# A change to a kernel

A Trainium2 kernel in Tile for eight cores. Each change is traced through the code before it is run; then its result is given, and at the end why.

## The inputs

From the reference program:

~~~python
D_MODEL = 1024
BATCH = 1
SEQ = 1024
DEPTH = 1
N_BRANCHES = 4
MIX_W = D_MODEL // 4
N_GROUPS = 4
GROUP_W = MIX_W // N_GROUPS
POOL_WINDOWS = (2, 4, 8, 16)
SHORT_CONV_K = 3
CONFORMER_CONV_K = 31
CHUNK = 128
COL_POOL = 0
COL_SCONV = MIX_W
COL_CONF = 4 * MIX_W
COL_GMLP = 6 * MIX_W
COL_GATE = 8 * MIX_W
IN_COLS = COL_GATE + N_BRANCHES * D_MODEL
MEM_LEN = 256
N_XA_HEADS = 4
XA_HEAD_DIM = D_MODEL // N_XA_HEADS
N_EXPERTS = 16
N_EXPERT_GROUPS = 4
EXPERTS_PER_GROUP = N_EXPERTS // N_EXPERT_GROUPS
GROUP_SCORE_TOPK = 2
TOP_K = 2
D_EXPERT = D_MODEL // 4
ALPHA = (2 * DEPTH) ** 0.25
BETA = (8 * DEPTH) ** -0.25
LN_EPS = 1e-5
kernel_name = 'hybrid_gated_pool_conv_gmlp_xattn_grouped_moe'
~~~

The reference program's inputs, by name, type and shape, before any split over the cores:

~~~text
x: bfloat16 [1, 1024, 1024]
mem: bfloat16 [1, 256, 1024]
w_in: bfloat16 [1, 1024, 6144]
b_gate: bfloat16 [1, 4096]
pool_w: bfloat16 [1, 4, 64, 64]
pool_scale: bfloat16 [1, 256]
sc_conv_w: bfloat16 [1, 3, 256]
cf_conv_w: bfloat16 [1, 31, 256]
cf_ln_g: bfloat16 [1, 256]
cf_ln_b: bfloat16 [1, 256]
gm_ln_g: bfloat16 [1, 256]
gm_ln_b: bfloat16 [1, 256]
gm_ws: bfloat16 [1, 4, 128, 128]
gm_bs: bfloat16 [1, 4, 128]
w_branch: bfloat16 [1, 4, 256, 1024]
w_out: bfloat16 [1, 1024, 1024]
ln1_g: bfloat16 [1, 1024]
ln1_b: bfloat16 [1, 1024]
xa_wq: bfloat16 [1, 1024, 1024]
xa_wkv: bfloat16 [1, 1024, 2048]
xa_wo: bfloat16 [1, 1024, 1024]
ln2_g: bfloat16 [1, 1024]
ln2_b: bfloat16 [1, 1024]
router_w: bfloat16 [1024, 16]
router_b: bfloat16 [16]
moe_w_gu: bfloat16 [1, 16, 1024, 512]
moe_w_down: bfloat16 [1, 16, 256, 1024]
ln3_g: bfloat16 [1, 1024]
ln3_b: bfloat16 [1, 1024]
~~~

## The kernel

This version passes the check below. Parts that the changes do not touch are left out, as marked.

~~~python
import numpy as np
from contextlib import ExitStack
import concourse.bass as bass
from concourse import mybir
from concourse.libnrt import PhysicalAddress, get_dma_mask_from_physical, logical_to_physical_core_id
from concourse.kernels.custom_comms.operand import DstId, remote_transfer
from concourse.replica_groups import get_hbm_peer
F32 = mybir.dt.float32
I32 = mybir.dt.int32
BF16 = mybir.dt.bfloat16
ACT = mybir.ActivationFunctionType
ALU = mybir.AluOpType
AX = mybir.AxisListType
POOL = mybir.EngineType.Pool
FB = [mybir.EngineType.PE, mybir.EngineType.DVE, mybir.EngineType.Activation, mybir.EngineType.SP]
NCORES = 8
TOK = 128
D = 1024
HALO = 32
TH = TOK + HALO
TP = TH + TOK
NE = 16
CAP = 48
EPS = 1e-5
ALPHA = 2.0 ** 0.25
A2 = 2.0 * ALPHA
GROUPS = [list(range(8))]
def input_shard_spec():
    return {}
def _tables():
# ... lines 31 to 43 left out
    iota = np.tile(np.arange(CAP, dtype=np.float32) - 128.0, (128, 1))
    low = np.tile(np.tril(np.ones((4, 4), np.float32), -1).reshape(1, 16), (128, 1))
    ident = np.eye(128, dtype=np.float32)
# ... lines 47 to 50 left out
def _phys(lg, slot):
    return logical_to_physical_core_id(lg, slot, trn_type="TRN2")
def kernel(tc, ins, outs):
    nc = tc.nc
    out = outs[0]
    V = nc.vector
# ... lines 57 to 61 left out
    def wview(ap):
        return ap.rearrange("(k p) n -> p k n", p=128)
    def after(dma, dep):
        tc.add_manual_dep(dma.ins, dep.ins.name,
                          mybir.DependencyInfo(mybir.DependencyClass.Sync, mybir.DependencyReason.DATA),
                          reason="load order")
    def pair_send(cc, sem, dst, src):
        for arm in tc.SwitchCoreId([POOL], n=128):
            peer = get_hbm_peer(arm.pa)
            cc.remote_dma_fused([remote_transfer(dst_ids=[DstId(rid=peer.peer_routing_id, pnc=peer.peer_pid)],
                                                 dma_engine_mask=peer.peer_dma_mask, remote_sem=sem.sem, src=src, dst=dst)])
        cc.wait_inc(sem, 16, acquire=[dst])
    pid = nc.sync.partition_id()
    half = nc.sync.snap(pid % 2)
# ... lines 76 to 85 left out
    ):
        def pst(shape, dt=F32):
            return ps.tile(shape, dt, tag="ps", name="ps")
        def pe_warm(n):
            p_ = pst([128, 512])
            for _ in range(n):
                nc.tensor.matmul(p_[:], lhsT=ident, rhs=cst[:, 0:512], start=True, stop=True)
        def pbk(n=512):
            return psb.tile([128, n], F32, tag="pb", name="pb")
# ... lines 95 to 97 left out
        xo = ap.tile([128, D], BF16, name="xo")
        xh = ep.tile([HALO, D], BF16, name="xh")
        xp = ep.tile([128, D], BF16, name="xp")
        per = cp.tile([128, 35], F32, name="per")
        cst = cp.tile([128, 528 + CAP], BF16, name="cst")
        vr1 = cp.tile([68, 128], BF16, name="vr1")
        bgr = cp.tile([16, 128], BF16, name="bgr")
        vr2 = cp.tile([10, 128], BF16, name="vr2")
        vr3 = cp.tile([32, 128], BF16, name="vr3")
        ident, idhi, idlo, tri, iota = (cst[:, 0:128], cst[:, 128:256], cst[:, 256:384], cst[:, 384:512],
                                        cst[:, 512:512 + CAP])
        low = cst[:, 512 + CAP:528 + CAP]
        ws_in = cp.tile([128, 4, 128], BF16, name="ws_in")
        pw_in = cp.tile([128, 2, 64], BF16, name="pw_in")
        gmrow = cp.tile([1, 512], BF16, name="gmrow")
        memt = ep.tile([128, 2, D], BF16, name="memt")
        wk = ep.tile([128, 8, 128], BF16, name="wk")
        wv = ep.tile([128, 8, 128], BF16, name="wv")
        kvw = wview(ins["xa_wkv"][0])
        wout = wp.tile([128, 8, D], BF16, name="wout", tag="wout")
        wq = wp.tile([128, 8, D], BF16, name="wq", tag="wq")
        kv = ap.tile([128, 8, 512], BF16, name="kv")
        brP = ap.tile([128, 4, 2, 128], BF16, name="brP")
        mgR = ap.tile([128, 4, 128], BF16, name="mgR")
        l1b = cp.tile([128, 2, D], BF16, name="l1b")
        wbr = ep.tile([128, 4, 2, 512], BF16, name="wbr")
        def v128(ap_):
            return ap_.rearrange("(r c) -> r c", c=128)
        def load_in(c0, parts=1):
            t = ep.tile([128, 8, 512], BF16, name="w%d" % c0, tag="w%d" % c0)
            n = 8 // parts
            for q in range(parts):
                nc.sync.dma_start(out=t[:, q * n:q * n + n, :], in_=w_in[:, q * n:q * n + n, c0:c0 + 512])
            return t
        def load_gate(b, dep=None):
            t = ep.tile([128, 8, 512], BF16, name="wg%d" % b, tag=("wg0", "wg1", "w1024", "w1536")[b])
            d = nc.sync.dma_start(out=t[:], in_=w_in[:, :, bass.ds(half * 512 + (2048 + b * 1024), 512)])
            if dep is not None:
                after(d, dep)
            return t
        vpos = {"cf": 0, "sc": 62, "bg": 68, "cf_ln_g": 0, "cf_ln_b": 2, "pool_scale": 4, "gm_bs": 6,
                "ln1_g": 10, "ln1_b": 18, "ln2_g": 26, "ln2_b": 34}
        def vcol(nm, i):
            return vc2[:, vpos[nm] + i:vpos[nm] + i + 1]
        def scw(i):
            return vc1[:, 62 + i:63 + i]
        def rstd_of(mv, eps):
            ve = sp.tile([128, 1], F32, tag="ve", name="ve")
            V.tensor_scalar(ve[:], mv[:, 1:2], eps, None, ALU.add)
            rs = sp.tile([128, 1], F32, tag="rs", name="rs")
            nc.gpsimd.tensor_tensor(rs[:], ve[:], mhalf[:], ALU.pow)
            return rs
        cca = ctx.enter_context(ExitStack())
        ordered = ctx.enter_context(ExitStack())
        ordered.enter_context(tc.manual_schedule(engines={mybir.EngineType.PE, mybir.EngineType.DVE,
                                                          mybir.EngineType.Activation, mybir.EngineType.SP}))
# ... lines 154 to 176 left out
        ones1 = cp.tile([1, 128], BF16, name="ones1")
        V.memset(ones1[:], 1.0)
        mhalf = cp.tile([128, 1], F32, name="mhalf")
        V.memset(mhalf[:], -0.5)
        bd = cp.tile([128, 2, 128], BF16, name="bd")
        V.memset(bd[:], 0.0)
        warm = cp.tile([1, 1], F32, name="warm")
# ... lines 184 to 186 left out
        cfb = cp.tile([128, 62], BF16, name="cfb")
        nc.scalar.copy(cfb[:], vps[:, 0:62])
        vc1 = cp.tile([128, 68], F32, name="vc1")
        V.tensor_copy(vc1[:], vps[:])
        xT = ap.tile([128, 8, TP], BF16, name="xT")
# ... lines 192 to 202 left out
        diag = ep.tile([128, 62, 128], BF16, name="diag")
# ... lines 204 to 207 left out
        cc = cca.enter_context(tc.collective(replica_groups=GROUPS, shared_outs=[kv[:], brP[:], mgR[:]], sems=3))
        s_kv, s_br, s_mg = cc.sems
        last_mm = [None]
        def proj2(wt, c, n=TH):
            p_ = pst([128, 2, n])
            for h in range(2):
                for k in range(8):
                    last_mm[0] = nc.tensor.matmul(p_[:, h, :], lhsT=wt[:, k, c + h * 128:c + h * 128 + 128],
                                                  rhs=xT[:, k, TH - n:TH], start=k == 0, stop=k == 7)
            return p_
        pb = proj2(w_cf, 256)
        pa = proj2(w_cf, 0)
        th = ep.tile([128, 2, TH], F32, name="th")
        nc.scalar.activation(th[:], pb[:], ACT.Tanh, scale=0.5)
        z = ep.tile([128, 2, TH], BF16, name="z")
# ... lines 223 to 228 left out
        uv = ep.tile([128, 512], F32, name="uv")
        nc.scalar.activation(uv[:], puv[:], ACT.Gelu_apprx_tanh)
        st2 = sp.tile([128, 6], F32, tag="st", name="st")
        mv2 = sp.tile([128, 2], F32, tag="mv", name="mv")
# ... lines 233 to 242 left out
        gmb = ep.tile([128, 512], F32, name="gmb")
        nc.scalar.copy(gmb[:], pgb[:])
        wsm = ep.tile([128, 4, 128], BF16, name="wsm")
        wsT = ep.tile([128, 4, 128], BF16, name="wsT")
# ... lines 247 to 254 left out
        vc2 = cp.tile([128, 42], F32, name="vc2")
        V.tensor_copy(vc2[:, 0:10], vps2[:])
        halfv = cp.tile([128, 4], F32, name="halfv")
# ... lines 258 to 260 left out
        hbg = cp.tile([128, 16], F32, name="hbg")
        V.tensor_scalar(hbg[:], vps3[:], 0.5, None, ALU.mult)
        vn = ep.tile([128, 256], F32, name="vn")
        vb = ep.tile([128, 256], BF16, name="vb")
# ... lines 265 to 269 left out
        after(nc.sync.dma_start(out=wk[:], in_=kvw[:, :, bass.ds(pid * 128, 128)]), got_s2)
        after(nc.sync.dma_start(out=wv[:], in_=kvw[:, :, bass.ds(pid * 128 + 1024, 128)]), got_s2)
# ... lines 272 to 275 left out
        cg = ep.tile([128, 2, TH], F32, name="cg")
# ... lines 277 to 281 left out
        brT = ep.tile([128, 4, 2, 128], BF16, name="brT")
        st = sp.tile([128, 6], F32, tag="st", name="st")
        mv = sp.tile([128, 2], F32, tag="mv", name="mv")
        V.bn_stats(st[:], pcv[:])
        V.bn_aggr(mv[:], st[:])
        rs = rstd_of(mv, 4.0 * EPS)
        cn = ep.tile([128, 256], BF16, name="cn")
        V.tensor_scalar(cn[:], pcv[:], mv[:, 0:1], rs[:], ALU.subtract, ALU.mult)
        pbg = proj2(w_s2, 0, 128)
        bg = ep.tile([128, 2, 128], F32, name="bg")
# ... lines 292 to 296 left out
        dt_ = ep.tile([128, 256], BF16, name="dt_")
# ... lines 298 to 303 left out
        for h in range(2):
            yh = es.tile([128, 128], F32, tag="yh", name="yh")
            tn = es.tile([128, 128], F32, tag="tn", name="tn")
# ... lines 307 to 315 left out
        cx = ep.tile([128, 2, TH], F32, name="cx")
        V.tensor_tensor(cx[:], cg[:], pxs[:], ALU.mult)
        zp = ep.tile([128, 2, TH], F32, name="zp")
# ... lines 319 to 323 left out
        acc = ep.tile([128, 2, 128], F32, name="acc")
# ... lines 325 to 329 left out
        s2 = ep.tile([128, 2, TH], F32, name="s2")
        s4 = ep.tile([128, 2, TH], F32, name="s4")
        s8 = ep.tile([128, TH], F32, name="s8")
        S = ep.tile([128, 2, 128], F32, name="S")
        pl = ep.tile([128, 2, 128], BF16, name="pl")
# ... lines 335 to 347 left out
        def gate(b, mid=None):
            wg = wgt[b]
            gt = ep.tile([128, 4, 256], F32, name="gt%d" % b)
# ... lines 351 to 364 left out
        macc = [ep.tile([128, 4, 128], F32, name="macc%d" % s) for s in range(2)]
        mgO = ap.tile([128, 4, 128], BF16, name="mgO")
        mgP = ap.tile([128, 4, 128], BF16, name="mgP")
        def term(b, s, j0=0, nj=4):
# ... lines 369 to 378 left out
            else:
                tm = es.tile([128, 4, 128], F32, tag="tm", name="tm")
# ... lines 381 to 393 left out
        memT = ep.tile([128, 8, 256], BF16, name="memT")
# ... lines 395 to 400 left out
        kvs = ep.tile([128, 512], BF16, name="kvs")
# ... lines 402 to 410 left out
        cc.remote_dma_broadcast_einops(kv[:], kvs[:], remote_sem=s_kv, repeat="R p f -> S p R f")
        cc.wait_inc(s_kv, 16, acquire=[kv[:]])
        vps4 = pst([128, 32], BF16)
        nc.tensor.transpose(vps4[:], vr3[:], ident[:32, :32])
        V.tensor_copy(vc2[:, 10:42], vps4[:])
        wov = ins["w_out"][0].rearrange("(k p) n -> p k n", p=128)
        wqv, wov2 = wview(ins["xa_wq"][0]), wview(ins["xa_wo"][0])
        g1 = gate(1)
        after(nc.sync.dma_start(out=wout[:, 0:4, :], in_=wov[:, bass.ds(half * 4, 4), :]), g1)
        after(nc.sync.dma_start(out=wout[:, 4:8, :], in_=wov[:, bass.ds(((pid + 1) % 2) * 4, 4), :]), g1)
        term(0, 0)
        g2 = gate(2)
        after(nc.sync.dma_start(out=wq[:, :, 0:512], in_=wqv[:, :, 0:512]), g2)
        term(0, 1)
        term(1, 0)
        term(1, 1)
        def mid3():
            term(2, 1)
            term(2, 0)
            term(3, 1, 0, 2)
            term(3, 0, 0, 2)
        gate(3, mid3)
        warm2 = cp.tile([1, 1], F32, name="warm2")
        nc.scalar.activation(warm2[:], gts[3][0:1, 3, 0:1], ACT.Exp, scale=0.0)
        term(3, 1, 2, 2)
        term(3, 0, 2, 2)
        pair_send(cc, s_mg, mgR[:], mgP[:])
        cca.close()
        pb1 = [pbk(), pbk()]
        for n in range(2):
            sl = slice(n * 512, (n + 1) * 512)
            nc.tensor.matmul(pb1[n][:], lhsT=idhi, rhs=xo[:, sl], start=True, stop=False)
            nc.tensor.matmul(pb1[n][:], lhsT=idlo, rhs=xo[:, sl], start=False, stop=False)
        for k0 in (0, 2):
            for n in range(2):
                sl = slice(n * 512, (n + 1) * 512)
                for k in range(k0, k0 + 2):
                    own_mg = nc.tensor.matmul(pb1[n][:], lhsT=mgO[:, k, :], rhs=wout[:, k, sl], start=False, stop=False)
        after(nc.sync.dma_start(out=wq[:, :, 512:1024], in_=wqv[:, :, 512:1024]), own_mg)
        for n in range(2):
            sl = slice(n * 512, (n + 1) * 512)
            for k in range(4):
                nc.tensor.matmul(pb1[n][:], lhsT=mgR[:, k, :], rhs=wout[:, 4 + k, sl], start=False, stop=k == 3)
        pe_warm(8)
        early.close()
        lp = ctx.enter_context(tc.sbuf_pool(name="late", bufs=1, reuse_waits="tile"))
        wo = lp.tile([128, 8, D], BF16, name="wo", tag="wo")
        wgu = lp.tile([128, 2, 8, 512], BF16, name="wgu")
        wdn = lp.tile([128, 2, 2, D], BF16, name="wdn")
        rw = lp.tile([128, 8, NE], BF16, name="rw")
        rb = lp.tile([1, NE], BF16, name="rb")
        l2b = lp.tile([128, 2, D], BF16, name="l2b")
        l3b = lp.tile([128, 2, D], BF16, name="l3b")
# ... lines 464 to 469 left out
        nc.sync.dma_start(out=rb[:], in_=ins["router_b"].rearrange("(a n) -> a n", a=1))
        for i, nm in enumerate(("ln2_g", "ln2_b")):
            nc.sync.dma_start(out=l2b[:, i, :], in_=ins[nm][0].partition_broadcast(128))
        for e in range(2):
            nc.sync.dma_start(out=wgu[:, e], in_=gu_d[bass.ds(pid * 2 + e, 1), :, :].rearrange("e (k p) n -> p (e k) n", p=128))
        nc.sync.dma_start(out=wdn[:], in_=dn_d[bass.ds(pid * 2, 2), :, :].rearrange("e (k p) n -> p e k n", p=128))
        for i, nm in enumerate(("ln3_g", "ln3_b")):
            nc.sync.dma_start(out=l3b[:, i, :], in_=ins[nm][0].partition_broadcast(128))
        def ln_stats(pb_, eps):
            st = sp.tile([128, 2, 6], F32, tag="lst", name="lst")
            for n in range(2):
                V.bn_stats(st[:, n, :], pb_[n][:])
            mv = sp.tile([128, 2], F32, tag="mv", name="mv")
            V.bn_aggr(mv[:], st[:].rearrange("p a b -> p (a b)"))
            rs = rstd_of(mv, eps)
            nb = sp.tile([128, 1], F32, tag="nb", name="nb")
            V.scalar_tensor_tensor(nb[:], mv[:, 0:1], -1.0, rs[:], ALU.mult, ALU.mult)
            return mv, rs, nb
        def norm_act(o, pb_, n, ln):
            sl = slice(n * 512, (n + 1) * 512)
            nc.scalar.activation(o[:, sl], pb_[n][:], ACT.Identity, scale=ln[1][:], bias=ln[2][:])
        def norm_dve(o, pb_, n, ln):
            sl = slice(n * 512, (n + 1) * 512)
            V.tensor_scalar(o[:, sl], pb_[n][:], ln[0][:, 0:1], ln[1][:], ALU.subtract, ALU.mult)
        ln1 = ln_stats(pb1, 4.0 * EPS)
        x1n = lp.tile([128, D], BF16, name="x1n")
        norm_act(x1n, pb1, 0, ln1)
        norm_dve(x1n, pb1, 1, ln1)
        x1T = lp.tile([128, 8, 128], BF16, name="x1T")
        pT = [pst([128, 4, 128], BF16) for _ in range(2)]
        for k in range(8):
            nc.tensor.transpose(pT[k // 4][:, k % 4, :], x1n[:, bass.ts(k, 128)], ident)
        for k in range(4):
            nc.scalar.activation(x1T[:, k, :], pT[0][:, k, :], ACT.Identity, scale=vcol("ln1_g", k), bias=vcol("ln1_b", k))
            V.tensor_scalar(x1T[:, 4 + k, :], pT[1][:, k, :], vcol("ln1_g", 4 + k), vcol("ln1_b", 4 + k), ALU.mult, ALU.add)
        x1f = lp.tile([128, D], F32, name="x1f")
        x1hi = lp.tile([128, D], BF16, name="x1hi")
        x1lo = lp.tile([128, D], BF16, name="x1lo")
        for n in range(2):
            norm_act(x1f, pb1, n, ln1)
        for n in range(2):
            sl = slice(n * 512, (n + 1) * 512)
            nc.gpsimd.tensor_tensor(x1f[:, sl], x1f[:, sl], l1b[:, 0, sl], ALU.mult)
        onec = lp.tile([128, 1], BF16, name="onec")
        nc.gpsimd.memset(onec[:], 1.0)
        onesf = lp.tile([1, 128], F32, name="onesf")
        nc.gpsimd.memset(onesf[:], 1.0)
        rwf = lp.tile([128, 8, NE], F32, name="rwf")
        nc.gpsimd.tensor_copy(rwf[:], rw[:])
        rwg = lp.tile([128, 8, NE], F32, name="rwg")
        o = vpos["ln2_g"]
        nc.gpsimd.tensor_tensor(rwg[:], rwf[:], vc2[:, o:o + 8].rearrange("p (k o) -> p k o", o=1).to_broadcast([128, 8, NE]), ALU.mult)
        rwh = lp.tile([128, 8, NE], BF16, name="rwh")
        rwl = lp.tile([128, 8, NE], BF16, name="rwl")
        nc.gpsimd.tensor_copy(rwh[:], rwg[:])
        nc.gpsimd.tensor_tensor(rwl[:], rwg[:], rwh[:], ALU.subtract)
        qT = lp.tile([128, 8, 128], BF16, name="qT")
        psc = {}
        nmx = sp.tile([128, 4], F32, tag="nmx", name="nmx")
        ssum = sp.tile([128, 4], F32, tag="ssum", name="ssum")
        rsum = sp.tile([128, 4], F32, tag="rsum", name="rsum")
        ex = lp.tile([128, 4, 256], BF16, name="ex")
        PT = lp.tile([128, 8, 128], BF16, name="PT")
        oT = lp.tile([128, 8, 128], BF16, name="oT")
        def q_(h):
            pq = pst([128, 2, 128])
            for j in range(2):
                c = (2 * h + j) * 128
                for k in range(8):
                    nc.tensor.matmul(pq[:, j, :], lhsT=wq[:, k, c:c + 128], rhs=x1T[:, k, :], start=k == 0, stop=k == 7)
            V.tensor_scalar(qT[:, 2 * h:2 * h + 2, :], pq[:], 1.0 / 16.0, None, ALU.mult)
        def s_(h):
            hs = slice(h, h + 1)
            psc[h] = pbk(256)
            for j in range(2):
                nc.tensor.matmul(psc[h][:], lhsT=qT[:, 2 * h + j, :], rhs=kv[:, 2 * h + j, 0:256], start=j == 0, stop=j == 1)
            V.tensor_reduce(nmx[:, hs], psc[h][:], AX.X, ALU.max, negate=True)
            nc.scalar.activation(ex[:, h, :], psc[h][:], ACT.Exp, bias=nmx[:, hs], accum_out=ssum[:, hs])
        def sm_(h):
            hs = slice(h, h + 1)
            V.reciprocal(rsum[:, hs], ssum[:, hs])
            V.tensor_scalar(ex[:, h, :], ex[:, h, :], rsum[:, hs], 1.0 / ALPHA, ALU.mult, ALU.mult)
        def t_(h):
            pp = pst([128, 2, 128], BF16)
            for a in range(2):
                nc.tensor.transpose(pp[:, a, :], ex[:, h, a * 128:(a + 1) * 128], ident)
            nc.scalar.copy(PT[:, 2 * h:2 * h + 2, :], pp[:])
        def o_(h):
            po = pst([128, 2, 128])
            for j in range(2):
                for a in range(2):
                    nc.tensor.matmul(po[:, j, :], lhsT=kv[:, 2 * h + j, 256 + a * 128:384 + a * 128],
                                     rhs=PT[:, 2 * h + a, :], start=a == 0, stop=a == 1)
            V.tensor_copy(oT[:, 2 * h:2 * h + 2, :], po[:])
        pb2 = []
        def hi_(n):
            sl = slice(n * 512, (n + 1) * 512)
            nc.scalar.copy(x1hi[:, sl], x1f[:, sl])
            nc.gpsimd.tensor_tensor(x1lo[:, sl], x1f[:, sl], x1hi[:, sl], ALU.subtract)
        def resid(n):
            sl = slice(n * 512, (n + 1) * 512)
            pb2.append(pbk())
            nc.tensor.matmul(pb2[n][:], lhsT=ones1[:], rhs=l1b[0:1, 1, sl], start=True, stop=False)
            nc.tensor.matmul(pb2[n][:], lhsT=ident, rhs=x1hi[:, sl], start=False, stop=False)
            nc.tensor.matmul(pb2[n][:], lhsT=ident, rhs=x1lo[:, sl], start=False, stop=False)
        q_(0)
        q_(1)
# ... lines 577 to 598 left out
        for n in range(2):
            sl = slice(n * 512, (n + 1) * 512)
            for k in range(8):
                nc.tensor.matmul(pb2[n][:], lhsT=oT[:, k, :], rhs=wo[:, k, sl], start=False, stop=k == 7)
        prb = pst([1, NE])
        for k in range(8):
            nc.tensor.matmul(prb[:], lhsT=vcol("ln2_b", k), rhs=rwf[:, k, :], start=k == 0, stop=k == 7)
        crow = lp.tile([1, NE], F32, name="crow")
        V.tensor_tensor(crow[:], prb[:], rb[:], ALU.add)
        pe_warm(12)
        identf = lp.tile([128, 128], F32, name="identf")
        nc.gpsimd.tensor_copy(identf[:], ident)
        ln2 = ln_stats(pb2, EPS / (ALPHA * ALPHA))
        x2f = lp.tile([128, D], F32, name="x2f")
        norm_act(x2f, pb2, 0, ln2)
        norm_dve(x2f, pb2, 1, ln2)
        x2n = lp.tile([128, D], BF16, name="x2n")
        for n in range(2):
            nc.gpsimd.tensor_copy(x2n[:, n * 512:(n + 1) * 512], x2f[:, n * 512:(n + 1) * 512])
        pT = [pst([128, 4, 128]) for _ in range(2)]
        xhi = [lp.tile([128, 4, 128], BF16, name="xhi%d" % b) for b in range(2)]
        xlo = [lp.tile([128, 4, 128], BF16, name="xlo%d" % b) for b in range(2)]
        plg = pst([128, NE])
        nc.tensor.matmul(plg[:], lhsT=onesf[:], rhs=crow[:], start=True, stop=False)
        for b in range(2):
            for k in range(4):
                nc.tensor.transpose(pT[b][:, k, :], x2f[:, bass.ts(b * 4 + k, 128)], identf[:])
        for b in range(2):
            nc.scalar.copy(xhi[b][:], pT[b][:])
            V.tensor_tensor(xlo[b][:], pT[b][:], xhi[b][:], ALU.subtract)
        for b in range(2):
            for k in range(4):
                for r_ in (rwh, rwl):
                    nc.tensor.matmul(plg[:], lhsT=xhi[b][:, k, :], rhs=r_[:, b * 4 + k, :], start=False, stop=False)
        for b in range(2):
            for k in range(4):
                nc.tensor.matmul(plg[:], lhsT=xlo[b][:, k, :], rhs=rwh[:, b * 4 + k, :], start=False, stop=b == 1 and k == 3)
        pe_warm(11)
        e_ = sp.tile([128, NE], F32, tag="e_", name="e_")
        nc.scalar.activation(e_[:], plg[:], ACT.Exp, scale=-1.0)
        V.tensor_scalar(e_[:], e_[:], 1.0, None, ALU.add)
        sc = lp.tile([128, 4, 4], F32, name="sc")
        V.reciprocal(sc[:].rearrange("p g e -> p (g e)"), e_[:])
        warm3 = cp.tile([1, 1], F32, name="warm3")
        nc.scalar.activation(warm3[:], e_[0:1, 0:1], ACT.Silu)
        def rank(v, g, name):
            d_ = lp.tile([128, g, 4, 4], F32, name="d" + name)
            t_ = lp.tile([128, g, 4, 4], F32, name="t" + name)
            r_ = lp.tile([128, g, 4], F32, name="r" + name)
            V.tensor_tensor(d_[:], v.rearrange("p g (o j) -> p g o j", o=1).to_broadcast([128, g, 4, 4]),
                            v.rearrange("p g (i o) -> p g i o", o=1).to_broadcast([128, g, 4, 4]), ALU.subtract)
            lw = low.rearrange("p (o i j) -> p o i j", o=1, i=4).to_broadcast([128, g, 4, 4])
            V.scalar_tensor_tensor(t_[:], d_[:], 0.0, lw, ALU.is_equal, ALU.mult)
            V.scalar_tensor_tensor(t_[:], d_[:], 0.0, t_[:], ALU.is_gt, ALU.add)
            V.tensor_reduce(r_[:], t_[:], AX.X, ALU.add)
            return r_
        rk = rank(sc[:], 4, "e")
        top = lp.tile([128, 4, 4], F32, name="top")
        V.tensor_scalar(top[:], rk[:], 1.5, None, ALU.is_lt)
        vals = lp.tile([128, 4, 4], F32, name="vals")
        V.scalar_tensor_tensor(vals[:], rk[:], 1.5, sc[:], ALU.is_lt, ALU.mult)
        gs = lp.tile([128, 1, 4], F32, name="gs")
        V.tensor_reduce(gs[:, 0, :], vals[:], AX.X, ALU.add)
        gr = rank(gs[:], 1, "g")
        first = gr[:, 0, :].rearrange("p (g o) -> p g o", o=1).to_broadcast([128, 4, 4])
        sel = lp.tile([128, NE], BF16, name="sel")
        V.scalar_tensor_tensor(sel[:].rearrange("p (g e) -> p g e", g=4), first, 0.5, top[:], ALU.is_lt, ALU.mult)
        ppos = pst([128, NE])
        nc.tensor.matmul(ppos[:], lhsT=tri, rhs=sel[:], start=True, stop=True)
        pcnt = pst([1, NE])
        nc.tensor.matmul(pcnt[:], lhsT=onec[:], rhs=sel[:], start=True, stop=True)
        S1 = [lp.tile([128, 8, CAP], BF16, name="S1%d" % e) for e in range(2)]
        pposv = ppos[:].rearrange("p (c e o) -> p e c o", e=2, o=1)
        def slots(e):
            V.tensor_tensor(S1[e][:], iota.rearrange("p (o j) -> p o j", o=1).to_broadcast([128, 8, CAP]),
                            pposv[:, e].to_broadcast([128, 8, CAP]), ALU.is_equal)
        xs = [lp.tile([128, 2, 8, 4, CAP], BF16, name="xs%d" % e) for e in range(2)]
        xr = [lp.tile([128, 2, 8, 4, CAP], BF16, name="xr%d" % e) for e in range(2)]
        yr = lp.tile([128, 8192], BF16, name="yr", tag="wo")
        yrv = [yr[:, 0:4096].rearrange("p (r c) -> p r c", r=8), yr[:, 4096:6144].rearrange("p (r c) -> p r c", r=8),
               yr[:, 6144:8192].rearrange("p (r c) -> p r c", r=8)]
        allo = wp.tile([128, 2, 7, 512], BF16, name="allo", tag="wq")
        ccb = ctx.enter_context(ExitStack())
        cc = ccb.enter_context(tc.collective(replica_groups=GROUPS, sems=9,
                                             shared_outs=[xr[0][:], xr[1][:], yr[:], allo[:]]))
        s_x, s_y, s_o = cc.sems[0:4], cc.sems[4:7], cc.sems[7:9]
        def dispatch(e, kh, pool):
            for k4 in range(4):
                k = kh * 4 + k4
                p_ = pool()
                pv_ = p_[:, 0:8 * CAP].rearrange("p (s c) -> p s c", s=8)
                nc.tensor.matmul(pv_, lhsT=x2n[:, bass.ts(k, 128)], rhs=S1[e][:], start=True, stop=True)
                if k % 2:
                    nc.scalar.activation(xs[e][:, kh, :, k4, :], pv_, ACT.Identity, scale=vcol("ln2_g", k), bias=vcol("ln2_b", k))
                else:
                    V.tensor_scalar(xs[e][:, kh, :, k4, :], pv_, vcol("ln2_g", k), vcol("ln2_b", k), ALU.mult, ALU.add)
            sem = s_x[e * 2 + kh]
            cc.remote_dma_broadcast_einops(xr[e][:, kh].rearrange("p r k c -> p r (k c)"),
                                           xs[e][:, kh].rearrange("p s k c -> p s (k c)"),
                                           remote_sem=sem, rearrange="R p S f -> S p R f")
            cc.wait_inc(sem, 16, acquire=[xr[e][:, kh]])
        x2b = lp.tile([128, D], BF16, name="x2b")
        cmax = lp.tile([1, 1], F32, name="cmax")
        flag = lp.tile([1, 1], I32, name="flag")
        for n in range(2):
            sl = slice(n * 512, (n + 1) * 512)
            nc.gpsimd.tensor_tensor(x2b[:, sl], x2f[:, sl], l2b[:, 0, sl], ALU.mult)
        cu = lp.tile([128, 4, 4], F32, name="cu")
        cuf = cu[:].rearrange("p g e -> p (g e)")
        csum = sp.tile([128, 1], F32, tag="cs", name="cs")
        comb = lp.tile([128, NE], F32, name="comb")
        V.scalar_tensor_tensor(cu[:], first, 0.5, vals[:], ALU.is_lt, ALU.mult)
        V.tensor_reduce(csum[:], cuf, AX.X, ALU.add)
        V.reciprocal(csum[:], csum[:])
        nc.gpsimd.tensor_scalar(comb[:], cuf, csum[:], 1.0 / ALPHA, ALU.mult, ALU.mult)
        ovw = lp.tile([128, NE], F32, name="ovw")
        slots(0)
        V.tensor_reduce(cmax[:], pcnt[:], AX.X, ALU.max)
        V.tensor_scalar(flag[:], cmax[:], float(CAP), None, ALU.is_gt)
        V.scalar_tensor_tensor(ovw[:], ppos[:], float(CAP - 128), comb[:], ALU.is_ge, ALU.mult)
        dispatch(0, 0, lambda: pst([128, 512]))
        slots(1)
        dispatch(0, 1, lambda: pst([128, 512]))
        combv = comb[:].rearrange("p (c e o) -> p e c o", e=2, o=1)
        G0 = lp.tile([128, 2, 8, 2, 64], BF16, name="G0")
        G = lp.tile([128, 2, 8, 128], BF16, name="G")
        nc.gpsimd.memset(G0[:], 0.0)
        for e in range(2):
            nc.gpsimd.tensor_tensor(G0[:, e, :, :, 0:CAP], S1[e][:].rearrange("p c (o j) -> p c o j", o=1).to_broadcast([128, 8, 2, CAP]),
                                    combv[:, e].rearrange("p c (o q) -> p c o q", o=1).to_broadcast([128, 8, 2, CAP]), ALU.mult)
        ysd = wp.tile([128, 8192], BF16, name="ysd", tag="wout")
        pf = [pbk(), pbk()]
        for n in range(2):
            sl = slice(n * 512, (n + 1) * 512)
            nc.tensor.matmul(pf[n][:], lhsT=ones1[:], rhs=l2b[0:1, 1, sl], start=True, stop=False)
            nc.tensor.matmul(pf[n][:], lhsT=ident, rhs=x2b[:, sl], start=False, stop=False)
        pe_warm(3)
        def g_transpose(e):
            for c in range(0, 8, 4):
                pgt = psb.tile([128, 4, 128], BF16, tag="pb", name="pgt")
                for j in range(4):
                    nc.tensor.transpose(pgt[:, j, :], G0[:, e, c + j].rearrange("p h j -> p (h j)"), ident)
                nc.scalar.copy(G[:, e, c:c + 4, :], pgt[:])
        hT = lp.tile([128, 2, 2, 8, 64], BF16, name="hT")
        nc.gpsimd.memset(hT[:], 0.0)
        ysv = [ysd[:, 0:4096].rearrange("p (r c) -> p r c", r=8), ysd[:, 4096:6144].rearrange("p (r c) -> p r c", r=8),
               ysd[:, 6144:8192].rearrange("p (r c) -> p r c", r=8)]
        def y_send(i):
            cc.remote_dma_broadcast_einops(yrv[i], ysv[i], remote_sem=s_y[i], rearrange="R p S f -> S p R f")
            cc.wait_inc(s_y[i], 16, acquire=[yrv[i]])
        def combine(e, dst, src, last):
            for c in range(8):
                for h in range(2):
                    hs = slice(h * 64, h * 64 + 64)
                    nc.tensor.matmul(dst(h), lhsT=G[hs, e, c, :], rhs=src[hs, c, :], start=False, stop=last and c == 7)
        for e in range(2):
            pgu = [pst([128, 8, CAP]) for _ in range(4)]
            for kh in range(2):
                for i in range(4):
                    c = (i % 2) * 256 + (i // 2) * 128
                    for k in range(4):
                        nc.tensor.matmul(pgu[i][:], lhsT=wgu[:, e, kh * 4 + k, c:c + 128], rhs=xr[e][:, kh, :, k, :],
                                         start=kh == 0 and k == 0, stop=kh == 1 and k == 3)
                    if kh and i % 2:
                        f = i // 2
                        sg = sp.tile([128, 8, CAP], F32, tag="sg", name="sg")
                        nc.scalar.activation(sg[:], pgu[i - 1][:], ACT.Silu)
                        V.tensor_tensor(hT[:, e, f, :, 0:CAP], sg[:], pgu[i][:], ALU.mult)
                if e == 0 and kh == 0:
                    for q in range(2):
                        dispatch(1, q, pbk)
                    g_transpose(0)
                    g_transpose(1)
            if e == 0:
                for r_ in range(8):
                    p_ = pst([128, 512])
                    for f in range(2):
                        for h in range(2):
                            nc.tensor.matmul(p_[h * 64:h * 64 + 64, :], lhsT=hT[:, e, f, r_, :],
                                             rhs=wdn[:, e, f, h * 512:(h + 1) * 512], start=f == 0, stop=f == 1)
                    if r_ % 2:
                        V.tensor_copy(ysv[0][:, r_, :], p_[:])
                    else:
                        nc.scalar.copy(ysv[0][:, r_, :], p_[:])
                y_send(0)
            else:
                combine(0, lambda h: pf[h][:], yrv[0], False)
                for q in range(2):
                    for r_ in range(0, 8, 2):
                        p_ = pst([128, 2, 256])
                        for r2 in range(2):
                            for f in range(2):
                                for h in range(2):
                                    c = h * 512 + q * 256
                                    nc.tensor.matmul(p_[h * 64:h * 64 + 64, r2, :], lhsT=hT[:, e, f, r_ + r2, :],
                                                     rhs=wdn[:, e, f, c:c + 256], start=f == 0, stop=f == 1)
                        if r_ % 4:
                            V.tensor_copy(ysv[1 + q][:, r_:r_ + 2, :], p_[:])
                        else:
                            nc.scalar.copy(ysv[1 + q][:, r_:r_ + 2, :], p_[:])
                    y_send(1 + q)
        for q in range(2):
            if q:
                pe_warm(3)
            combine(1, lambda h: pf[h][:, q * 256:(q + 1) * 256], yrv[1 + q], q == 1)
        over = nc.values_load(flag[0:1, 0:1], engines=FB, min_val=0, max_val=1)
        with tc.If(over > 0):
            x2T = x1hi[:].rearrange("p (k t) -> p k t", k=8)
            acc, hfT = x1f, x1lo[:, 0:256].rearrange("p (f t) -> p f t", f=2)
            sgf = sp.tile([128, 256], F32, tag="sgf", name="sgf", bufs=1)
            hf = sp.tile([128, 256], BF16, tag="hf", name="hf", bufs=1)
            wg_e = wgu[:, 0]
            wd_e = wdn[:, 0]
            V.memset(acc[:], 0.0)
            for k in range(8):
                p_ = pst([128, 128], BF16)
                nc.tensor.transpose(p_[:], x2n[:, bass.ts(k, 128)], ident)
                V.tensor_scalar(x2T[:, k, :], p_[:], vcol("ln2_g", k), vcol("ln2_b", k), ALU.mult, ALU.add)
            for e in range(NE):
                nc.sync.dma_start(out=wg_e, in_=wview(gu_d[e]))
# ... lines 819 to 825 left out
                for f in range(2):
                    nc.tensor.transpose(ph[:, f, :], hf[:, bass.ts(f, 128)], ident)
                V.tensor_copy(hfT, ph[:])
                for n in range(2):
                    sl = slice(n * 512, (n + 1) * 512)
                    py = pst([128, 512])
                    for f in range(2):
                        nc.tensor.matmul(py[:], lhsT=hfT[:, f, :], rhs=wd_e[:, f, sl], start=f == 0, stop=f == 1)
                    V.scalar_tensor_tensor(acc[:, sl], py[:], ovw[:, e:e + 1], acc[:, sl], ALU.mult, ALU.add)
            for n in range(2):
                V.tensor_tensor(pf[n][:], pf[n][:], acc[:, n * 512:(n + 1) * 512], ALU.add)
        st = sp.tile([128, 2, 6], F32, tag="lst", name="lst")
        for n in range(2):
            V.bn_stats(st[:, n, :], pf[n][:])
        mv = sp.tile([128, 2], F32, tag="mv", name="mv")
        V.bn_aggr(mv[:], st[:].rearrange("p a b -> p (a b)"))
        rs = rstd_of(mv, EPS / (ALPHA * ALPHA))
        x3g = lp.tile([128, D], F32, name="x3g")
        of = lp.tile([128, D], BF16, name="of")
        for n in range(2):
            sl = slice(n * 512, (n + 1) * 512)
            V.scalar_tensor_tensor(x3g[:, sl], pf[n][:], mv[:, 0:1], l3b[:, 0, sl], ALU.subtract, ALU.mult)
        for n in range(2):
            sl = slice(n * 512, (n + 1) * 512)
            V.scalar_tensor_tensor(of[:, sl], x3g[:, sl], rs[:], l3b[:, 1, sl], ALU.mult, ALU.add)
        for arm in tc.SwitchCoreId([POOL], n=512):
            rank_ = arm.logical % 8
            slot = arm.node_id_4
            base = arm.logical - rank_
            if rank_:
                to = _phys(base, slot)
                pa = PhysicalAddress.from_phys(to)
                for n in range(2):
                    cc.remote_dma_fused([remote_transfer(
                        dst_ids=[DstId(rid=pa.rid, pnc=pa.pnc)],
                        dma_engine_mask=get_dma_mask_from_physical(arm.pa.phys, to), remote_sem=s_o[n].sem,
                        src=of[:, n * 512:(n + 1) * 512], dst=allo[:, n, rank_ - 1, :])])
            else:
                m = sum(bin(get_dma_mask_from_physical(_phys(base + r_, slot), arm.pa.phys)).count("1")
                        for r_ in range(1, 8))
                for n in range(2):
                    cc.wait_inc(s_o[n], m, acquire=[allo[:, n]])
        with tc.If(pid == 0):
            nc.sync.dma_start(out=out[0][0:128, :], in_=of[:])
            for n in range(2):
                nc.sync.dma_start(out=out[0][128:1024, n * 512:(n + 1) * 512].rearrange("(r p) f -> p r f", p=128), in_=allo[:, n])
        ccb.close()
~~~

## The check

Each version is built for the chip and then run in the instruction-level simulator with its race detector on. The run must end, and the outputs must be finite and agree with the reference within bounds. A version can fail by a data race, a semaphore race, a deadlock, NaN or inf, wrong values, a read of memory that it has not written, or a refusal by the build. The simulator fills memory that was never written with NaN and refuses most reads of bytes that still belong to an earlier tile. Tile gives a tile its slot at its first write; tiles of one tag take their slots in the order in which the code first writes them, while other ready work may be reordered; a deadlock over slots is found when the kernel is built.

## Change 1, to the kernel above

~~~diff
--- before.py
+++ after.py
@@ -677,26 +677,28 @@
         yr = lp.tile([128, 8192], BF16, name="yr", tag="wo")
         yrv = [yr[:, 0:4096].rearrange("p (r c) -> p r c", r=8), yr[:, 4096:6144].rearrange("p (r c) -> p r c", r=8),
                yr[:, 6144:8192].rearrange("p (r c) -> p r c", r=8)]
-        allo = wp.tile([128, 2, 7, 512], BF16, name="allo", tag="wq")
+        allo = wp.tile([128, 4, 7, 256], BF16, name="allo", tag="wq")
         ccb = ctx.enter_context(ExitStack())
-        cc = ccb.enter_context(tc.collective(replica_groups=GROUPS, sems=9,
+        cc = ccb.enter_context(tc.collective(replica_groups=GROUPS, sems=11,
                                              shared_outs=[xr[0][:], xr[1][:], yr[:], allo[:]]))
-        s_x, s_y, s_o = cc.sems[0:4], cc.sems[4:7], cc.sems[7:9]
-        def dispatch(e, kh, pool):
-            for k4 in range(4):
-                k = kh * 4 + k4
-                p_ = pool()
-                pv_ = p_[:, 0:8 * CAP].rearrange("p (s c) -> p s c", s=8)
-                nc.tensor.matmul(pv_, lhsT=x2n[:, bass.ts(k, 128)], rhs=S1[e][:], start=True, stop=True)
-                if k % 2:
-                    nc.scalar.activation(xs[e][:, kh, :, k4, :], pv_, ACT.Identity, scale=vcol("ln2_g", k), bias=vcol("ln2_b", k))
-                else:
-                    V.tensor_scalar(xs[e][:, kh, :, k4, :], pv_, vcol("ln2_g", k), vcol("ln2_b", k), ALU.mult, ALU.add)
-            sem = s_x[e * 2 + kh]
-            cc.remote_dma_broadcast_einops(xr[e][:, kh].rearrange("p r k c -> p r (k c)"),
-                                           xs[e][:, kh].rearrange("p s k c -> p s (k c)"),
-                                           remote_sem=sem, rearrange="R p S f -> S p R f")
-            cc.wait_inc(sem, 16, acquire=[xr[e][:, kh]])
+        s_x, s_y, s_o = cc.sems[0:4], cc.sems[4:7], cc.sems[7:11]
+        def dispatch(e, k, pool):
+            kh, k4 = k // 4, k % 4
+            p_ = pool()
+            pv_ = p_[:, 0:8 * CAP].rearrange("p (s c) -> p s c", s=8)
+            nc.tensor.matmul(pv_, lhsT=x2n[:, bass.ts(k, 128)], rhs=S1[e][:], start=True, stop=True)
+            if k % 2:
+                nc.scalar.activation(xs[e][:, kh, :, k4, :], pv_, ACT.Identity, scale=vcol("ln2_g", k), bias=vcol("ln2_b", k))
+            else:
+                V.tensor_scalar(xs[e][:, kh, :, k4, :], pv_, vcol("ln2_g", k), vcol("ln2_b", k), ALU.mult, ALU.add)
+            if k4 == 3:
+                sem = s_x[e * 2 + kh]
+                cc.remote_dma_broadcast_einops(xr[e][:, kh].rearrange("p r k c -> p r (k c)"),
+                                               xs[e][:, kh].rearrange("p s k c -> p s (k c)"),
+                                               remote_sem=sem, rearrange="R p S f -> S p R f")
+                cc.wait_inc(sem, 16, acquire=[xr[e][:, kh]])
+        def full():
+            return pst([128, 512])
         x2b = lp.tile([128, D], BF16, name="x2b")
         cmax = lp.tile([1, 1], F32, name="cmax")
         flag = lp.tile([1, 1], I32, name="flag")
@@ -716,9 +718,13 @@
         V.tensor_reduce(cmax[:], pcnt[:], AX.X, ALU.max)
         V.tensor_scalar(flag[:], cmax[:], float(CAP), None, ALU.is_gt)
         V.scalar_tensor_tensor(ovw[:], ppos[:], float(CAP - 128), comb[:], ALU.is_ge, ALU.mult)
-        dispatch(0, 0, lambda: pst([128, 512]))
+        for k in range(4):
+            dispatch(0, k, full)
         slots(1)
-        dispatch(0, 1, lambda: pst([128, 512]))
+        for k in range(4, 8):
+            dispatch(0, k, full)
+        for k in range(4):
+            dispatch(1, k, full)
         combv = comb[:].rearrange("p (c e o) -> p e c o", e=2, o=1)
         G0 = lp.tile([128, 2, 8, 2, 64], BF16, name="G0")
         G = lp.tile([128, 2, 8, 128], BF16, name="G")
@@ -728,11 +734,11 @@
                                     combv[:, e].rearrange("p c (o q) -> p c o q", o=1).to_broadcast([128, 8, 2, CAP]), ALU.mult)
         ysd = wp.tile([128, 8192], BF16, name="ysd", tag="wout")
         pf = [pbk(), pbk()]
-        for n in range(2):
-            sl = slice(n * 512, (n + 1) * 512)
-            nc.tensor.matmul(pf[n][:], lhsT=ones1[:], rhs=l2b[0:1, 1, sl], start=True, stop=False)
-            nc.tensor.matmul(pf[n][:], lhsT=ident, rhs=x2b[:, sl], start=False, stop=False)
-        pe_warm(3)
+        def qcols(t):
+            return t.rearrange("p (h q c) -> p q h c", h=2, q=2)
+        for q in range(2):
+            nc.tensor.matmul(pf[q][:], lhsT=ones1[:], rhs=qcols(l2b[0:1, 1, :])[:, q], start=True, stop=False)
+            nc.tensor.matmul(pf[q][:], lhsT=ident, rhs=qcols(x2b[:])[:, q], start=False, stop=False)
         def g_transpose(e):
             for c in range(0, 8, 4):
                 pgt = psb.tile([128, 4, 128], BF16, tag="pb", name="pgt")
@@ -746,11 +752,12 @@
         def y_send(i):
             cc.remote_dma_broadcast_einops(yrv[i], ysv[i], remote_sem=s_y[i], rearrange="R p S f -> S p R f")
             cc.wait_inc(s_y[i], 16, acquire=[yrv[i]])
-        def combine(e, dst, src, last):
+        def combine(e, q, src):
             for c in range(8):
                 for h in range(2):
                     hs = slice(h * 64, h * 64 + 64)
-                    nc.tensor.matmul(dst(h), lhsT=G[hs, e, c, :], rhs=src[hs, c, :], start=False, stop=last and c == 7)
+                    nc.tensor.matmul(pf[q][:, h * 256:(h + 1) * 256], lhsT=G[hs, e, c, :], rhs=src[hs, c, :],
+                                     start=False, stop=e == 1 and c == 7 and h == 1)
         for e in range(2):
             pgu = [pst([128, 8, CAP]) for _ in range(4)]
             for kh in range(2):
@@ -759,16 +766,14 @@
                     for k in range(4):
                         nc.tensor.matmul(pgu[i][:], lhsT=wgu[:, e, kh * 4 + k, c:c + 128], rhs=xr[e][:, kh, :, k, :],
                                          start=kh == 0 and k == 0, stop=kh == 1 and k == 3)
+                    if e == 0 and kh == 0:
+                        dispatch(1, 4 + i, pbk)
                     if kh and i % 2:
                         f = i // 2
                         sg = sp.tile([128, 8, CAP], F32, tag="sg", name="sg")
                         nc.scalar.activation(sg[:], pgu[i - 1][:], ACT.Silu)
                         V.tensor_tensor(hT[:, e, f, :, 0:CAP], sg[:], pgu[i][:], ALU.mult)
-                if e == 0 and kh == 0:
-                    for q in range(2):
-                        dispatch(1, q, pbk)
-                    g_transpose(0)
-                    g_transpose(1)
+            g_transpose(e)
             if e == 0:
                 for r_ in range(8):
                     p_ = pst([128, 512])
@@ -782,7 +787,8 @@
                         nc.scalar.copy(ysv[0][:, r_, :], p_[:])
                 y_send(0)
             else:
-                combine(0, lambda h: pf[h][:], yrv[0], False)
+                for q in range(2):
+                    combine(0, q, yrv[0][:, :, q * 256:(q + 1) * 256])
                 for q in range(2):
                     for r_ in range(0, 8, 2):
                         p_ = pst([128, 2, 256])
@@ -797,10 +803,15 @@
                         else:
                             nc.scalar.copy(ysv[1 + q][:, r_:r_ + 2, :], p_[:])
                     y_send(1 + q)
+        st = sp.tile([128, 2, 6], F32, tag="lst3", name="lst3", bufs=1)
+        def stats(q):
+            V.bn_stats(st[:, q, :], pf[q][:])
         for q in range(2):
             if q:
                 pe_warm(3)
-            combine(1, lambda h: pf[h][:, q * 256:(q + 1) * 256], yrv[1 + q], q == 1)
+            combine(1, q, yrv[1 + q])
+            if q == 0:
+                stats(0)
         over = nc.values_load(flag[0:1, 0:1], engines=FB, min_val=0, max_val=1)
         with tc.If(over > 0):
             x2T = x1hi[:].rearrange("p (k t) -> p k t", k=8)
@@ -833,21 +844,22 @@
                         nc.tensor.matmul(py[:], lhsT=hfT[:, f, :], rhs=wd_e[:, f, sl], start=f == 0, stop=f == 1)
                     V.scalar_tensor_tensor(acc[:, sl], py[:], ovw[:, e:e + 1], acc[:, sl], ALU.mult, ALU.add)
             for n in range(2):
-                V.tensor_tensor(pf[n][:], pf[n][:], acc[:, n * 512:(n + 1) * 512], ALU.add)
-        st = sp.tile([128, 2, 6], F32, tag="lst", name="lst")
-        for n in range(2):
-            V.bn_stats(st[:, n, :], pf[n][:])
+                V.tensor_tensor(pf[n][:].rearrange("p (h c) -> p h c", h=2), pf[n][:].rearrange("p (h c) -> p h c", h=2),
+                                qcols(acc[:])[:, n], ALU.add)
+            stats(0)
+        stats(1)
         mv = sp.tile([128, 2], F32, tag="mv", name="mv")
         V.bn_aggr(mv[:], st[:].rearrange("p a b -> p (a b)"))
         rs = rstd_of(mv, EPS / (ALPHA * ALPHA))
         x3g = lp.tile([128, D], F32, name="x3g")
         of = lp.tile([128, D], BF16, name="of")
-        for n in range(2):
-            sl = slice(n * 512, (n + 1) * 512)
-            V.scalar_tensor_tensor(x3g[:, sl], pf[n][:], mv[:, 0:1], l3b[:, 0, sl], ALU.subtract, ALU.mult)
-        for n in range(2):
-            sl = slice(n * 512, (n + 1) * 512)
-            V.scalar_tensor_tensor(of[:, sl], x3g[:, sl], rs[:], l3b[:, 1, sl], ALU.mult, ALU.add)
+        for q in range(2):
+            V.scalar_tensor_tensor(x3g[:, q * 512:(q + 1) * 512].rearrange("p (h c) -> p h c", h=2),
+                                   pf[q][:].rearrange("p (h c) -> p h c", h=2), mv[:, 0:1], qcols(l3b[:, 0, :])[:, q],
+                                   ALU.subtract, ALU.mult)
+        cols = [slice(h * 512 + q * 256, h * 512 + q * 256 + 256) for q in range(2) for h in range(2)]
+        for n in range(4):
+            V.scalar_tensor_tensor(of[:, cols[n]], x3g[:, n * 256:(n + 1) * 256], rs[:], l3b[:, 1, cols[n]], ALU.mult, ALU.add)
         for arm in tc.SwitchCoreId([POOL], n=512):
             rank_ = arm.logical % 8
             slot = arm.node_id_4
@@ -855,18 +867,18 @@
             if rank_:
                 to = _phys(base, slot)
                 pa = PhysicalAddress.from_phys(to)
-                for n in range(2):
+                for n in range(4):
                     cc.remote_dma_fused([remote_transfer(
                         dst_ids=[DstId(rid=pa.rid, pnc=pa.pnc)],
                         dma_engine_mask=get_dma_mask_from_physical(arm.pa.phys, to), remote_sem=s_o[n].sem,
-                        src=of[:, n * 512:(n + 1) * 512], dst=allo[:, n, rank_ - 1, :])])
+                        src=of[:, cols[n]], dst=allo[:, n, rank_ - 1, :])])
             else:
                 m = sum(bin(get_dma_mask_from_physical(_phys(base + r_, slot), arm.pa.phys)).count("1")
                         for r_ in range(1, 8))
-                for n in range(2):
+                for n in range(4):
                     cc.wait_inc(s_o[n], m, acquire=[allo[:, n]])
         with tc.If(pid == 0):
             nc.sync.dma_start(out=out[0][0:128, :], in_=of[:])
-            for n in range(2):
-                nc.sync.dma_start(out=out[0][128:1024, n * 512:(n + 1) * 512].rearrange("(r p) f -> p r f", p=128), in_=allo[:, n])
+            for n in range(4):
+                nc.sync.dma_start(out=out[0][128:1024, cols[n]].rearrange("(r p) f -> p r f", p=128), in_=allo[:, n])
         ccb.close()
~~~

### Trace

1. The diff in order.
 - `allo` becomes `[128, 4, 7, 256]` under the same tag `"wq"`; `sems` goes from 9 to 11; `s_o` is `cc.sems[7:11]`.
 - `dispatch(e, k, pool)` now handles one k, and sends when `k4 == 3`; `full()` allocates from tag "ps".
 - `dispatch(1, 0..3)` moves ahead of G0; `dispatch(1, 4..7)` is spread over `i` in the first pass, on tag "pb".
 - `pf` is re-laid: bank `pf[q]` holds quarter q of both column halves. `qcols` gives the matching views, and one `pe_warm(3)` goes.
 - `combine(e, q, src)` writes `pf[q][:, h*256:(h+1)*256]`; the callers change.
 - `g_transpose(e)` moves to the end of each expert's kh loop.
 - `stats(0)` runs early on the new tag `lst3`, and again inside the If; the If's addition, `x3g`, `of`, the sends, the waits and the output use four pieces.

2. `allo` space: old 2*7*512*2 = 14336 bytes per partition, new 4*7*256*2 = 14336. Its slot is unchanged. Semaphores: 0..3 for x, 4..6 for y, 7..10 for o, eleven in total, and `cc.sems[7:11]` has four. Each is used once by `dst=allo[:, n, rank_ - 1, :]` and met by `wait_inc(s_o[n], m, ...)`, where m sums seven senders' mask bits. No two pieces share a semaphore.

3. Dispatch coverage. For e=0, k=0..3 gives kh=0, and the send follows k=3 on `s_x[0]`; k=4..7 sends on `s_x[1]`. For e=1, k=0..3 sends on `s_x[2]`; in the loop `dispatch(1, 4 + i, pbk)` with i=0..3 gives k=4..7, and the last sends on `s_x[3]`. Every `xs[e][:, kh, :, k4, :]` is written before its send. `slots(1)` precedes every use of `S1[1]`. All is covered.

4. Could a slot or Pool wait cycle appear? `full()` tiles are released by one evacuation each, before `pgu` takes its four. In the loop, pf holds two "pb" slots and each `dispatch(1, 4 + i, pbk)` needs one more, the same kind of demand as before. The number of buffers is left out. The PE's `pgu` products wait on `xr[0]`, whose sends depend on nothing later in PE order. `dispatch(1, 7)` precedes the e=1 products that read `xr[1]`. No cycle is visible.

5. G. `g_transpose(0)` ends pass e=0, and `combine(0, ...)` runs in pass e=1 after `g_transpose(1)`. `combine(1, ...)` comes later still. G is written before each read, and G0 for both experts is filled by Pool before the loop.

6. Column algebra. `yrv[0]` holds, in partition half h, output columns h*512 + c with c in 0..511. Slicing c from q*256 gives h*512 + q*256 onward, placed at `pf[q][:, h*256:...]`. For e=1, `c = h * 512 + q * 256` is what `wdn` supplies, so `yrv[1 + q]` matches. `qcols` splits columns as (h q c), and `[:, q]` is `[p, 2, 256]` in that same order. `cols` lists (q,h) = (0,0), (0,1), (1,0), (1,1): starts 0, 512, 256, 768. `x3g[:, n*256:...]` is ordered q then h, which agrees. The seed product writes a flat `[128, 512]` output from a `[1, 2, 256]` operand: 512 elements on both sides. The builder's view of that shape difference is not shown.

7. Accumulation flags. The start for each `pf[q]` covers the whole bank, once. All later products have `start=False`, and `stop` falls at e=1, c=7, h=1. No second start clears the bits. By values the group is sound, provided the writes land.

8. Do those writes land without meeting each other? `lhsT=G[hs, e, c, :]` with `hs = slice(h * 64, h * 64 + 64)` has K=64: h=0 sits on rows 0..63, h=1 on rows 64..127. These are two row tiles of one tiling mode. Before, `dst(h)` was `pf[h][:]` or a slice of it, so row tile 0 wrote only bank pf[0] and row tile 64 only bank pf[1].

9. First trips now, for `combine(0, 0, ...)`: c=0, h=0 writes `pf[0][:, 0:256]` from rows 0..63; c=0, h=1 writes `pf[0][:, 256:512]` from rows 64..127. Middle, c=4: the same pair, again both in pf[0]. Last, c=7: the same. Both outputs cover all 128 partitions, so every quadrant of the bank is shared. `combine(0, 1, ...)` and both e=1 calls repeat this: 16 products each, alternating row tiles, one bank.

10. Is anything ordering the two? They are neighbours in the PE stream, with neither data dependency nor semaphore between them; the column ranges are disjoint. The Trainium skill's page "TensorE: Matmul & The Clock Gate" states that matmuls of distinct row groups run concurrently, with starts about 4 ns apart. A 256-column stream lasts at least about 107 ns, so the pair overlaps. In-order start and end do not stop that overlap.

11. Does disjointness of columns help? The Trainium skill's page "PSUM — Partial Sum Buffer" says different row tiles cannot access one bank at once, that software must keep them apart, and that two such writes in one bank and quadrant raised the collision error at four or more columns per product. Here there are 256. Tile gives two TensorE instructions on one bank queue order only, which across row tiles does not suffice. The conflict therefore stands.

12. Is the other 64-wide code similar? The down projection writes `p_[h * 64:h * 64 + 64, ...]` with K=128: these are column tiles on disjoint partitions, which may share a bank. `stats(0)` reads pf[0] on VectorE after the last write to it, while the PE goes on in pf[1], another bank. The If's addition has one PSUM input, with acc in SBUF, and `stats(0)` is redone after it. `lst3` receives both halves of st before `bn_aggr`. These places hold.

13. Weighing: the values, semaphores and slots trace through cleanly, and step 6's shape question is a lesser risk of refusal. The overlap in steps 8 to 11 is met on every schedule, since PE order is fixed and the pairs are adjacent. The forecast is that the run is stopped at the first pair in `combine(0, 0, ...)` by a PSUM bank conflict between row tiles 0 and 64 in pf[0].

Verdict before the run: it fails with a data race (chance of passing: 8 in 100).

### Result

The version failed with a data race.

~~~text
concourse.bass_interp.WorkerRaceCondition: Worker process crashed during simulation: 1 (exit code 1), 2 (exit code 1), 3 (exit code 1), 6 (exit code 1), 7 (exit code 1)
Worker 1 raised bass_rust.PsumBankConflict: PSUM bank conflict (core 0): PE WRITE(pb_1644) and the earlier PE WRITE(pb_1644) both use PSUM bank 4, partitions 0-31, and nothing orders them: the earlier instruction is PE instruction #1571 and engine PE is only synchronized with PE instructions through #1489. PSUM collision: two Tensor Engine matmuls from different row tiles (stationary operands at SBUF partitions 0 and 64, tiling mode 64x128) write the same PSUM bank quadrant (partitions 0-127 and 0-127) without ordering. The PE array runs different row tiles of one tiling mode concurrently; on  [cut]
Prior Instruction I-1824 :  PE Matmult wait:S[DMAHOSTGEN1_88]>=48 out=[dt.float32@pb_1644_set:[[512, 128], [1, 256]]] in=[dt.bfloat16@yr_1574_set:[[8192, 64], [1, 256]], dt.bfloat16@G_1639_set:[[2048, 64], [1, 128]]] start_tensor_calc=False stop_tensor_calc=False tile_size=(64, 128) tile_position=(0, 0) ldweights=False  layer=timed_kernel
Current Instruction I-1825 :  PE Matmult out=[dt.float32@pb_1644_set+256:[[512, 128], [1, 256]]] in=[dt.bfloat16@yr_1574_set+524288:[[8192, 64], [1, 256]], dt.bfloat16@G_1639_set+131072:[[2048, 64], [1, 128]]] start_tensor_calc=False stop_tensor_calc=False tile_size=(64, 128) tile_position=(64, 0) ldweights=False  layer=timed_kernel
Prior Instruction Traceback:
File "kernel.py", line 791, in kernel
combine(0, q, yrv[0][:, :, q * 256:(q + 1) * 256])
File "kernel.py", line 759, in combine
nc.tensor.matmul(pf[q][:, h * 256:(h + 1) * 256], lhsT=G[hs, e, c, :], rhs=src[hs, c, :],
~~~

## Trying a fix

Steps 8 to 11 found it: I-1824 and I-1825 are the c=0 pair of `combine(0, 0, ...)`, row tiles 0 and 64, both in bank 4. A repair needs one row tile per bank; zero-padded 128-row weights supply it, keeping the new `pf` layout.

~~~diff
--- before.py
+++ after.py
@@ -610,5 +610,5 @@
         nc.gpsimd.tensor_copy(identf[:], ident)
         ln2 = ln_stats(pb2, EPS / (ALPHA * ALPHA))
-        x2f = lp.tile([128, D], F32, name="x2f")
+        x2f = lp.tile([128, D], F32, name="x2f", tag="x2f")
         norm_act(x2f, pb2, 0, ln2)
         norm_dve(x2f, pb2, 1, ln2)
@@ -728,5 +728,7 @@
         combv = comb[:].rearrange("p (c e o) -> p e c o", e=2, o=1)
         G0 = lp.tile([128, 2, 8, 2, 64], BF16, name="G0")
-        G = lp.tile([128, 2, 8, 128], BF16, name="G")
+        G = [lp.tile([128, 2, 8, 128], BF16, name="Gh%d" % h, tag=("Gh0", "x2f")[h]) for h in range(2)]
+        for h in range(2):
+            nc.gpsimd.memset(G[h][:], 0.0)
         nc.gpsimd.memset(G0[:], 0.0)
         for e in range(2):
@@ -745,5 +747,7 @@
                 for j in range(4):
                     nc.tensor.transpose(pgt[:, j, :], G0[:, e, c + j].rearrange("p h j -> p (h j)"), ident)
-                nc.scalar.copy(G[:, e, c:c + 4, :], pgt[:])
+                for h in range(2):
+                    hs = slice(h * 64, h * 64 + 64)
+                    nc.scalar.copy(G[h][hs, e, c:c + 4, :], pgt[hs, :, :])
         hT = lp.tile([128, 2, 2, 8, 64], BF16, name="hT")
         nc.gpsimd.memset(hT[:], 0.0)
@@ -756,6 +760,5 @@
             for c in range(8):
                 for h in range(2):
-                    hs = slice(h * 64, h * 64 + 64)
-                    nc.tensor.matmul(pf[q][:, h * 256:(h + 1) * 256], lhsT=G[hs, e, c, :], rhs=src[hs, c, :],
+                    nc.tensor.matmul(pf[q][:, h * 256:(h + 1) * 256], lhsT=G[h][:, e, c, :], rhs=src[:, c, :],
                                      start=False, stop=e == 1 and c == 7 and h == 1)
         for e in range(2):
~~~

Every combine product now spans rows 0 to 127, so no second row tile exists. The other half adds zero times finite `yr`: the zeroed columns of `hT` fill its padding. The second weight tile needs 4096 bytes per partition, exactly the slot of `x2f`, whose last printed reader precedes it. A left-out later reader of `x2f`, or a fault hidden behind the first in the new If or output code, remains the main risk. Chance of passing: 85 in 100.

The patched version passed the check.

The pass confirms the cure: each `combine` product takes all 128 partitions as its operands, so the pair no longer sits in two row tiles. The early `stats(0)` and the spread dispatches stay; the two tiles' overlap is given up. "A repair needs one row tile per bank" is too strong: an ordering between them would also serve. Sharing the tag of `x2f` was not tested alone, and the patched version was not run on a chip.

## Why change 1 failed

The rule that decides it is in the Trainium skill's PSUM page: different row tiles may not access one bank at the same time, and software must order them. Before the change, `dst(h)` chose `pf[h]` or a slice of it, so each row tile had its own bank.

The fault is real on the chip: that page measured the collision error for such pairs at four or more columns, and here there are 256.

The trace in hindsight. Steps 8 to 11 decided it, and the reported pair is the one that step 13 named. Recounted: 256 columns at 2.4 GHz is 106.7 ns, against starts about 4 ns apart; each call issues 16 products; `allo` is 14336 bytes in both shapes. Step 1 is wrong in part of its last point: the If's addition and `x3g` are done in two pieces, one for each bank; only `of`, the sends, the waits and the output of the gathered rows use four. Step 5 is loose in one phrase: `g_transpose(0)` comes after the kh loop of pass e=0 and does not end the pass, since the down projection and `y_send(0)` follow it; its order of writes and reads of G holds.

Step 6's doubt over the seed's shape is settled, since the workers reached simulation. Step 4 left the buffer count of "pb" open and rested partly on the left-out pool sizes; both versions built, so no slot cycle was found. The values in steps 6 and 7 and the main-path reads in step 12 were not run to the end in the failing version; the patched version keeps the layout of `pf` and passed. Whether the branch under `over > 0` ran is not shown.

To carry over. When a change re-lays PSUM accumulators, list for each bank the operand partitions of every matmul that writes it. Different row tiles of one tiling mode whose outputs share a quadrant, as the two 64-row tiles at partitions 0 and 64 do here, need separate banks, or an ordering between them, even if their columns are disjoint. Zero-padding the weights to 128 rows removes the second row tile, at the price of the overlap.
